# A change to a kernel

A Trainium2 kernel in Tile. Each change is traced through the code before it is run; then its result is given, and at the end why.

## The inputs

From the reference program:

~~~python
D_MODEL = 1024
BATCH = 1
SEQ = 512
DEPTH = 2
GRID_W = 64
CTX_LEN = 256
EPS = 1e-6
CONV_W = 3
W_GROUP = D_MODEL // 4
MIX_WIDTH = 4 * W_GROUP
S5_CH = 16
S5_GROUPS = W_GROUP // S5_CH
S5_STATE = 64
HY_ORDER = 2
HY_BANDS = 16
HY_EMB = 1 + 2 * HY_BANDS
HY_HIDDEN = 64
HY_TARGET = 1e-2
HY_FAST_PCT = 0.3
HY_SLOW_PCT = 1.5
RET_HEADS = 4
RET_DK = W_GROUP // RET_HEADS
RET_DV = W_GROUP // RET_HEADS
RET_CHUNK = 128
RET_ROPE_BASE = 10000.0
RET_DECAY_MIN_EXP = 5.0
RET_DECAY_MAX_EXP = 12.0
MLA_HEADS = 4
MLA_NOPE = 64
MLA_ROPE = 32
MLA_V = W_GROUP // MLA_HEADS
MLA_Q_RANK = 192
MLA_KV_RANK = 128
MLA_QK = MLA_NOPE + MLA_ROPE
Q_BLOCK = 128
ROPE_BASE = 10000.0
D_FF = 2816
OFF_HY = W_GROUP
OFF_RET = OFF_HY + 3 * W_GROUP
OFF_MLA = OFF_RET + 4 * W_GROUP
IN_WIDTH = OFF_MLA + MLA_Q_RANK + MLA_KV_RANK + MLA_ROPE
kernel_name = 'hybrid_parallel_heads_dit_block'
~~~

The reference program's inputs, by name, type and shape:

~~~text
x: float32 [1, 512, 1024]
c: float32 [1, 1024]
ctx: float32 [1, 256, 1024]
c_ctx: float32 [1024]
ada_w: float32 [2, 1024, 6144]
ada_b: float32 [2, 6144]
norm_g: float32 [2, 4, 1024]
w_in: float32 [2, 1024, 2400]
w_out: float32 [2, 1024, 1024]
s5_lam_re: float32 [2, 2, 16, 64]
s5_lam_im: float32 [2, 2, 16, 64]
s5_log_dt: float32 [2, 2, 16]
s5_b_re: float32 [2, 2, 16, 64, 16]
s5_b_im: float32 [2, 2, 16, 64, 16]
s5_c_re: float32 [2, 2, 16, 16, 64]
s5_c_im: float32 [2, 2, 16, 16, 64]
s5_d: float32 [2, 256]
s5_glu_w: float32 [2, 256, 256]
s5_glu_b: float32 [2, 256]
hy_conv_w: float32 [2, 3, 768]
hy_conv_b: float32 [2, 768]
hy_w1: float32 [2, 33, 64]
hy_b1: float32 [2, 64]
hy_w2: float32 [2, 64, 64]
hy_b2: float32 [2, 64]
hy_w3: float32 [2, 64, 1024]
hy_freq: float32 [2, 64]
hy_deltas: float32 [2, 1024]
hy_bias: float32 [2, 2, 256]
ret_decay_exp: float32 [2, 2, 4]
ret_gn_g: float32 [2, 256]
mla_q_norm_g: float32 [2, 192]
mla_kv_norm_g: float32 [2, 128]
mla_w_uq: float32 [2, 192, 384]
mla_w_ukv: float32 [2, 128, 512]
ffn_w_up: float32 [2, 1024, 5632]
ffn_conv_w: float32 [2, 3, 5632]
ffn_conv_b: float32 [2, 5632]
ffn_w_down: float32 [2, 2816, 1024]
~~~

## The kernel

This version passes the check below. Parts that the changes do not touch are left out, as marked.

~~~python
import math
from contextlib import ExitStack, contextmanager
import numpy as np
import concourse.bass as bass
import concourse.tile as tile
from concourse import mybir
from concourse._compat import with_exitstack
F32 = mybir.dt.float32
F32R = mybir.dt.float32r
I32 = mybir.dt.int32
AF = mybir.ActivationFunctionType
ALU = mybir.AluOpType
AX = mybir.AxisListType
PSUM = bass.MemoryType.PSUM
DRAM = bass.MemoryType.DRAM
L = 2
D = 1024
NC, NL = 256, 512
NT = NC + NL
KD = D // 128
DFF = 2816
NFF = DFF // 128
EPS = 1e-6
NCH = NT // 8
MAGIC = 12582912.0
TWO_PI = 6.283185
# ... lines 27 to 29 left out
FFG = [2, 4, 4, 4, 4, 4]
WPRIO = 300
W_BG0, W_BG1, W_ADA, W_J, W_B = (0, 1, 2, 3), 4, 1, 2, 2
REUSE = "pool"
P_BG, P_A, P_B, P_ADA = 0, 0, 0, 0
W_FF = 1
NMM = 4
def _c(a):
    return np.ascontiguousarray(a, dtype=np.float32)
def _dft_tables(n):
    n2 = 2 * n
    R = n2 // 128
# ... lines 42 to 55 left out
    nyq[:, 0] = alt
    fwd.append([cA0, cA4, sA0, sA4])
    wt = np.where(q == 0, 1.0, 2.0) / n2
    inv.append([(cA0 * wt).T, (sA0 * wt).T, (cA4 * 2 / n2).T, (sA4 * 2 / n2).T])
    spec = [[cA0, cA4, sA0, sA4, nyq]]
    sz = sA0.copy()
    sz[:, 0] = 0.0
    spec[0][2] = sz
    for r in range(1, h):
        w = 2 * np.pi * (R * q + r) * t1 / n2
        c, s = np.cos(w), np.sin(w)
        fwd.append([c, s, -s])
        inv.append([(c * 2 / n2).T, (s * 2 / n2).T, (-s * 2 / n2).T])
        spec.append([c, s, -s])
    tab = np.zeros((h, 128, 8, 128))
    sp = np.zeros((h, 128, 5, 128))
# ... lines 72 to 78 left out
def _consts():
    f = np.float32
    p = np.arange(128)
    out = {}
    out["ident"] = np.eye(128)
    out["sgn"] = np.where(p < 64, -1.0, 1.0)[:, None]
    m = np.arange(8)
# ... lines 86 to 103 left out
    out["rrope"] = np.stack([np.concatenate([c, c, c, c]), np.concatenate([-s, s, -s, s])], 1)
    row = np.repeat(np.arange(NL // 64), 64).astype(f)
    col = np.tile(np.arange(64), NL // 64).astype(f)
    ifr = (f(10000.0) ** (-np.arange(8, dtype=f) / f(8))).astype(f)
    ang = np.concatenate([row[:, None] * ifr, col[:, None] * ifr], -1)
    c, s = np.cos(ang).T, np.sin(ang).T
    out["mrope"] = np.stack([np.concatenate([c, c] * 4), np.concatenate([-s, s] * 4)], 1)
# ... lines 111 to 115 left out
def _pt(v):
    v = np.asarray(v)
    n = v.shape[-1] // 128
    return np.moveaxis(v.reshape(v.shape[:-1] + (n, 128)), -1, 0)
def _wtiles(w, nk):
    l, k, n = w.shape
    return _c(w.reshape(l, nk, 128, n // 128, 128).transpose(0, 3, 2, 1, 4))
def _layout(inp):
# ... lines 124 to 145 left out
    for g in FFG:
        blocks.append(wd[:, t0:t0 + g].transpose(0, 2, 3, 1, 4).reshape(L, 128, KD * g * 128))
        t0 += g
    o["w_down"] = _c(np.concatenate(blocks, -1))
# ... lines 150 to 169 left out
    def dup(v):
        v = v.transpose(3, 0, 1, 2)
        return np.concatenate([v, v], 0).reshape(128, L, 32)
    def pair(v):
        v = v.reshape(L, 2, 8, 2, 64).transpose(3, 4, 0, 1, 2)
        return v.reshape(128, L, 16)
# ... lines 176 to 192 left out
def tile_kernel(ctx, tc, I, out, dbg=None, upto=None):
    nc = tc.nc
    act, dve, pe, pool, sp = nc.scalar, nc.vector, nc.tensor, nc.gpsimd, nc.sync
    names = [0]
    def nm(s):
        names[0] += 1
        return f"{s}_{names[0]}"
    def new(p, shape, tag, dt=F32, **kw):
        return p.tile(list(shape), dt, tag=tag, name=nm(tag), **kw)
    def mkpool(name, **kw):
        return tc.tile_pool(name=nm(name), bufs=1, reuse_waits=REUSE, **kw)
    def tap(name, ap, a, b, k=None):
        if dbg is not None and name in dbg:
            d = dbg[name] if k is None else dbg[name][:, k]
            sp.dma_start(d[..., a:b], ap)
    con = ctx.enter_context(tc.tile_pool(name="con", bufs=1))
    dr = ctx.enter_context(tc.tile_pool(name="dr", bufs=1, space=DRAM))
    wp = ctx.enter_context(tc.tile_pool(name="wp", bufs=1))
    hp = ctx.enter_context(tc.tile_pool(name="hp", bufs=1))
    psp = ctx.enter_context(tc.tile_pool(name="psp", bufs=1, space=PSUM))
    def mm_ps():
        return new(psp, [128, 512], "mm", bufs=NMM)
    def sm_ps():
        return new(psp, [128, 512], "sm", bufs=8 - NMM)
    def st_tile(dt=F32):
        return new(wp, [128, NT], "st", dt, bufs=4)
    def cload(name, shape):
        t = new(con, shape, "c_" + name)
        sp.dma_start(t, I[name])
        return t
    ident = cload("k_ident", [128, 128])
    sgn = cload("k_sgn", [128, 1])
    ones = new(con, [128, 4], "ones")
    dve.memset(ones[:, 0:1], 1.0 / 32)
    dve.memset(ones[:, 1:2], 1.0 / 192)
    dve.memset(ones[:, 2:3], 1.0 / 128)
    dve.memset(ones[:, 3:4], 1.0)
    ones32 = new(con, [128, 32], "ones32")
    dve.memset(ones32, 1.0 / D)
    bones = new(con, [128, 2], "bones")
    dve.memset(bones, 0.0)
    dve.memset(bones[0:64, 0:1], 1.0 / 64)
    dve.memset(bones[64:128, 1:2], 1.0 / 64)
    ng = cload("norm_g", [128, L, 4, KD])
    adab = cload("ada_b", [128, L, 48])
    vec256 = cload("vec256", [128, L, 3, 2])
    hyv = cload("hy_v", [128, L, 6, 4])
    ffv = cload("ffn_v", [128, L, 44, 4])
    mlag = cload("mla_g", [128, L, 3])
    OFF, LEN = (0, NC), (NC, NL)
    SUBS = {0: [(0, 0)], 1: [(1, 0), (1, 256)]}
    def load_raw(src, n=1024):
        raw = new(wp, [128, 1024], "wr", bufs=3)
        sp.dma_start(raw[:, :n], src)
        return raw
    def split_w(raw, hi, lo):
        act.copy(hi, raw)
        dve.tensor_tensor(lo, raw, hi.bitcast(F32), ALU.subtract)
    def load_w(src):
        with tc.high_priority(offset=WPRIO):
            raw = load_raw(src)
            hi = new(wp, [128, 1024], "wh", F32R, bufs=3)
            lo = new(wp, [128, 1024], "wl", F32R, bufs=3)
            split_w(raw, hi, lo)
        return hi, lo
    def blk(w, n=128):
        return lambda k: (w[0][:, k * n:(k + 1) * n], w[1][:, k * n:(k + 1) * n])
    def passes(W, ks):
        n = len(ks)
        for i, k in enumerate(ks):
            wh, wl = W(k)
            yield wh, k, 0, i == 0, False
            yield wh, k, 1, False, False
            yield wl, k, 0, False, i == n - 1
    def dense(W, X, ks, segs, fine=False, outs=None):
        if outs is None:
            outs = {s: mm_ps()[:, :LEN[s]] for s in segs}
        if fine:
            for s in segs:
# ... lines 272 to 279 left out
    def of(H):
        return lambda k, s, j: H[s][j][:, k]
    def split(hi, lo, src):
        act.copy(hi, src)
        dve.tensor_tensor(lo, src, hi.bitcast(F32), ALU.subtract)
    def rsqrt_cols(p, src, n):
        v = new(p, [128, n], "rq_v")
        y = new(p, [128, n], "rq_y")
        a = new(p, [128, n], "rq_a")
        dve.tensor_scalar(v, src, EPS, None, ALU.add)
        dve.tensor_scalar(y.bitcast(I32), v.bitcast(I32), 1, 0x7FFFFFFF, ALU.logical_shift_right, ALU.bitwise_xor)
        dve.tensor_scalar(y, y, 2.0 ** -65.6, None, ALU.mult)
        for _ in range(3):
            dve.tensor_tensor(a, y, y, ALU.mult)
            dve.scalar_tensor_tensor(a, a, -0.5, v, ALU.mult, ALU.mult)
            dve.scalar_tensor_tensor(y, a, 1.5, y, ALU.add, ALU.mult)
        return y
    def rs_rows(p, items, chunks, w=1):
        ps = sm_ps()
        n = len(chunks) * w
        for i, c in enumerate(chunks):
            for j, (ap, rhs) in enumerate(items):
                pe.matmul(ps[:, i * w:(i + 1) * w], ap[:, c * 128:(c + 1) * 128], rhs,
                          start=(j == 0), stop=(j == len(items) - 1))
        return rsqrt_cols(p, ps[:, :n], n)
    def rs_bcast(ps, rs, cols):
        for i, c in enumerate(cols):
            pe.transpose(ps[:, i * 128:(i + 1) * 128], rs[:, c:c + 1].to_broadcast([128, 128]), ident)
    def conv3(u, outs, vw, segs):
        for s in segs:
            ps, o, m = outs[s], OFF[s], LEN[s]
            act.activation(u[:, o:o + m], ps, AF.Identity, bias=vw[:, 3:4], scale=vw[:, 1:2])
            dve.scalar_tensor_tensor(u[:, o + 1:o + m], ps[:, 0:m - 1], vw[:, 0:1], u[:, o + 1:o + m], ALU.mult, ALU.add)
            dve.scalar_tensor_tensor(u[:, o:o + m - 1], ps[:, 1:m], vw[:, 2:3], u[:, o:o + m - 1], ALU.mult, ALU.add)
    def dtile(shape, tag):
        return new(dr, shape, tag)
# ... lines 316 to 326 left out
    def ada_setup():
        c2 = new(con, [128, KD, 32], "ada_c")
        dve.memset(c2, 0.0)
        craw = new(con, [128, KD, 2], "ada_cr")
        sp.dma_start(craw, I["c"])
        act.activation(c2[:, :, 0:2], craw, AF.Silu)
        return c2
    mods = [(new(con, [128, 48, 2], f"mod{l}"), new(con, [128, 4, KD, 2], f"der{l}")) for l in range(L)]
    def ada(l, b):
        md, der = mods[l]
        ps = sm_ps()
        for k in range(KD):
            raws = []
            for h in range(2):
                raw = new(wp, [128, 1024], "ar", bufs=3)
                sp.dma_start(raw, I["ada_w"][l, b, k, h])
                raws.append(raw)
            for h in range(2):
                for j in range(2):
                    q = 32 * (2 * h + j)
                    pe.matmul(ps[q:q + 32], c2[:, k], raws[h][:, j * 512:(j + 1) * 512], start=(k == 0), stop=(k == KD - 1))
            yield
        row = new(wp, [128, 512], "ar", bufs=3)
        act.copy(row, ps)
        pt = sm_ps()
        for i in range(4):
            pe.transpose(pt[:, i * 128:(i + 1) * 128], row[:, i * 128:(i + 1) * 128], ident)
        for r in range(2):
            v = md[:, 16 * b:16 * b + 16, r].rearrange("p (j i) -> p i j", i=4)
            s = pt.rearrange("p (i j x) -> p i j x", i=4, x=32)[:, :, :, r]
            dve.tensor_tensor(v, s, adab[:, l, 16 * b:16 * b + 16].rearrange("p (j i) -> p i j", i=4), ALU.add)
        gb = lambda i: ng[:, l, i].unsqueeze(2).to_broadcast([128, KD, 2])
        if b == 0:
            dve.scalar_tensor_tensor(der[:, 0], md[:, 8:16], 1.0, gb(0), ALU.add, ALU.mult)
# ... lines 361 to 381 left out
    def sincos(ang, k, out_):
        dve.tensor_scalar(ang[:, 1], ang[:, 0], 0.25, None, ALU.add)
        dve.tensor_scalar(k, ang, MAGIC, MAGIC, ALU.add, ALU.subtract)
        dve.tensor_tensor(ang, ang, k, ALU.subtract)
        act.activation(out_, ang, AF.Sin, scale=TWO_PI)
    def s5_prep(l, p):
# ... lines 388 to 395 left out
        xr, tu = reduce_turns(p, lam, 32, "qa")
        bc8 = lambda ap: ap.unsqueeze(1).unsqueeze(3).to_broadcast([128, 2, 32, 8])
        p4 = pows.rearrange("p w (a b) -> p w a b", b=8)
        w4 = lambda ap: ap.rearrange("p (w a b) -> p w a b", w=2, b=8)
# ... lines 400 to 407 left out
        yield
        dve.tensor_tensor(trig, trig, mag.unsqueeze(1).to_broadcast([128, 2, 512]), ALU.mult)
        r8 = lambda ap: ap.rearrange("p (a b) -> p a b", b=8)
        A = [(trig[:, 1, 256 * w:256 * w + 256], trig[:, 0, 256 * w:256 * w + 256]) for w in range(2)]
        ar, ai = A[0]
# ... lines 413 to 421 left out
        dve.tensor_tensor(den, den, t0, ALU.add)
        dve.reciprocal(den, den)
        dve.tensor_tensor(cr, nr, lr, ALU.mult)
        dve.tensor_tensor(t0, ni, li, ALU.mult)
# ... lines 426 to 434 left out
        yield
        b16 = lambda ap: ap.unsqueeze(2).to_broadcast([128, 8, 16])
        pw4 = lambda ap, g: r8(ap)[:, g].unsqueeze(3).to_broadcast([128, 8, 8, 16])
        bm4 = lambda ap: ap.unsqueeze(2).to_broadcast([128, 8, 8, 16])
        for h in range(2):
            for d in (1, 0):
                g = slice(16 * d + 8 * h, 16 * d + 8 * h + 8)
                BC = new(p, [128, 4, 8, 16], "q_BC")
# ... lines 443 to 452 left out
                PB = new(p, [128, 8, 8, 16], "q_PB")
                pool.tensor_tensor(tp, pw4(ai, g), bm4(bb[:, 1]), ALU.mult)
                dve.tensor_tensor(PB, pw4(ar, g), bm4(bb[:, 0]), ALU.mult)
                dve.tensor_tensor(PB, PB, tp, ALU.add)
# ... lines 457 to 463 left out
                else:
                    ZB = new(p, [128, 8, 8, 16], "q_tp")
                    pool.memset(ZB[:, :, 0:7], 0.0)
                    act.copy(ZB[:, :, 7], b0)
                ps = sm_ps()
# ... lines 469 to 481 left out
                for q in range(2):
                    sb = new(p, [128, 512], "q_sb", bufs=2)
                    pt = sm_ps()
                    for i in range(4):
                        pe.transpose(pt[:, i * 128:(i + 1) * 128], fl(PB[:, 4 * q + i]), ident)
                    act.copy(sb, pt)
                    sp.dma_start(s5_SB[l][d][:, h * 1024 + q * 512:h * 1024 + (q + 1) * 512], sb)
                ca = new(p, [128, 8, 8, 16], "q_PB")
                tp = new(p, [128, 8, 8, 16], "q_tp")
                pool.tensor_tensor(tp, pw4(A[1][1], g), bm4(BC[:, 3]), ALU.mult)
                dve.tensor_tensor(ca, pw4(A[1][0], g), bm4(BC[:, 2]), ALU.mult)
                dve.tensor_tensor(ca, ca, tp, ALU.subtract)
# ... lines 494 to 550 left out
    def hy_spectra(l, p, n, nmx, dst):
        R = 2 * n // 128
# ... lines 553 to 562 left out
        def sine(ps, b, o):
            t = new(p, [64, 2, n], "y_kk")
            a, k = t[:, 0], t[:, 1]
            dve.tensor_scalar(a, ps, b, hs[:, 2:3], ALU.add, ALU.mult)
            dve.tensor_scalar(k, a, INV_2PI, MAGIC, ALU.mult, ALU.add)
            dve.tensor_scalar(k, k, MAGIC, None, ALU.subtract)
            for cw in (CW1, CW2, CW3):
                dve.scalar_tensor_tensor(a, k, -cw, a, ALU.mult, ALU.add)
            dve.tensor_scalar(a, a, 3.141592, -3.141592, ALU.min, ALU.max)
            act.activation(o, a, AF.Sin)
        h1 = new(p, [64, n], "y_win")
        h2 = new(p, [64, n], "y_h2")
        ps = sm_ps()
# ... lines 576 to 578 left out
        ps = sm_ps()
# ... lines 580 to 582 left out
        for o in range(2):
# ... lines 584 to 616 left out
            S = new(p, [128, T2, 256], "y_S")
# ... lines 618 to 622 left out
            for cl in range(R // 2):
# ... lines 624 to 626 left out
                B = lambda i: tb[:, i * 128:(i + 1) * 128]
# ... lines 628 to 649 left out
    def long_conv(p, z, n, nmx, K, o, tg):
        R = 2 * n // 128
        zo = z
        def al(nm_, shape):
            if nm_ == "pl":
                return st_tile()[:, :512].rearrange("p (a b) -> p a b", a=2)
            return new(p, shape, tg["o"], bufs=2)
        def pair():
            t = new(wp, [128, 1024], "wr", bufs=3).rearrange("p (x a b) -> p x a b", x=2, a=2)
            return t[:, 0], t[:, 1]
        gp = planes(al, z, R)
        Y = []
        def back(cl, B, ri):
            RE, IM = ri[:, 0], ri[:, 1]
            ps = sm_ps()
            f = ((4, RE, 5, IM), (6, RE, 7, IM)) if cl == 0 else ((3, RE, 5, IM), (4, RE, 3, IM))
            for dst, (b0, x0, b1, x1) in zip((ps[:, :256], ps[:, 256:]), f):
                pe.matmul(dst, B(b0), x0, start=True, stop=False)
                pe.matmul(dst, B(b1), x1, start=False, stop=True)
            y = new(p, [128, 2, 256], tg["y"], bufs=tg["ny"])
            act.copy(fl(y), ps)
            Y.append(y)
        pend = None
        for cl in range(R // 2):
            tb = new(wp, [128, 1024], "ar", bufs=3)
            sp.dma_start(tb, I["k_tab" + nmx][cl])
            B = lambda i, tb=tb: tb[:, i * 128:(i + 1) * 128]
# ... lines 677 to 679 left out
            P, Q = pl[:, 0], pl[:, 1]
# ... lines 681 to 699 left out
        if R == 4:
            A, B = Y
# ... lines 702 to 708 left out
        E, O = new(p, [128, 256], tg["o"], bufs=2), new(p, [128, 256], tg["o"], bufs=2)
# ... lines 710 to 726 left out
    def hyena(l, p, put, s, tg):
        n, t0, nmx = LEN[s], OFF[s], "cl"[s]
        K = hy_K[l] if s else hy_Kc
# ... lines 730 to 763 left out
    def s5_in(l, inproj):
        for i in range(2):
            o = inproj(i, (1, 0), True)
            t = st_tile().rearrange("p (j n) -> p j n", j=8)
            tv = t.rearrange("p j n -> p n j")
            act.copy(tv[:, 32:96], o[1].rearrange("p (n j) -> p n j", j=8))
            act.copy(tv[:, 0:32], o[0].rearrange("p (n j) -> p n j", j=8))
            u = s5_u[l][128 * i:128 * i + 128]
            sp.dma_start(u[:, :, 0:96], t)
            sp.dma_start(u[:, :, 96:128], t[:, :, 0:32])
    def s5_run(l, p, put, segs, busy):
# ... lines 775 to 777 left out
        U = new(p, [128, 16, 128], "A_U")
        T = new(p, [128, 16, 128], "A_T")
# ... lines 780 to 783 left out
        def states(qt, d):
            SB = new(p, [128, 4, 128], "A_SB", bufs=2)
            sp.dma_start(fl(SB), s5_SB[l][d][:, 512 * qt:512 * qt + 512])
            CA = new(p, [128, 4, 128], "A_CA", bufs=2)
# ... lines 788 to 792 left out
            for q in range(2):
                for r in range(2):
                    for e in range(2):
                        g = 2 * q + e
                        u = U[:, 4 * qt + g, 0:96] if d == 0 else U[:, 4 * qt + g, 127:31:-1]
                        pe.matmul(sv[64 * e:64 * e + 64, r, q * 96:(q + 1) * 96], SB[:, g, 64 * r:64 * r + 64], u,
                                  start=True, stop=True)
            cb = lambda i: rot[:, i:i + 1].to_broadcast([128, 2, 192])
            GT = new(p, [128, 2, 2, 192], "A_GT", bufs=2)
            HS = new(p, [128, 2, 2, 192], "A_HS", bufs=2)
            G, t, S = GT[:, 0], GT[:, 1], HS[:, 1]
            H = HS[:, 0].rearrange("p r (e n) -> p r e n", e=2)
# ... lines 805 to 811 left out
            tt(t, S, cb(0), ALU.mult)
            pool.memset(H[:, :, :, 0:1], 0.0)
            g2 = lambda ap: ap.rearrange("p (q n) -> p q n", q=2)[:, :, :95]
            for e in range(2):
                pr = slice(64 * e, 64 * e + 64)
                tt(H[0:64, :, e, 1:], g2(G[pr, 0]), g2(t[pr, 1]), ALU.subtract)
                tt(H[64:128, :, e, 1:], g2(G[pr, 1]), g2(t[pr, 0]), ALU.add)
            return qt, d, CA, H
        out_ = {}
        def outputs(qt, d, CA, H):
# ... lines 822 to 839 left out
            Y = out_["Y"]
            act.copy(Y[:, 4 * (qt % 2):4 * (qt % 2) + 4, n0:], yv[:, :, n0:])
            if qt % 2:
                for i in range(8):
                    sp.dma_start(yd[7 - i][:, 4 * qt - 4:4 * qt + 4, n0:], Y[16 * i:16 * i + 16, :, n0:])
        pend = None
        for qt in range(4):
            for d in range(2):
                a = states(qt, d)
                yield
                if pend:
                    outputs(*pend)
                    yield
                pend = a
        outputs(*pend)
        yield
        yr, un = [], []
        for i in range(2):
# ... lines 858 to 862 left out
            act.activation(t[:, :, n0:], t[:, :, n0:], AF.Gelu_apprx_tanh)
            yr.append(t)
            un.append(u.rearrange("p j n -> p (j n)"))
        gw = new(p, [128, 2, 256], "A_gw")
        sp.dma_start(gw, I["glu_w"][l])
# ... lines 868 to 870 left out
        for m in range(2):
# ... lines 872 to 880 left out
            for s in segs:
                put("cat5", m, s, un[m][:, OFF[s]:OFF[s] + LEN[s]])
            yield
    def ret_gamma(p):
        e = new(p, [128, 16], "g_e")
        sp.dma_start(e, I["rdec"])
        lg = new(con, [128, 2, 16], "lgam")
        t = [new(p, [128, 16], f"g_{i}") for i in range(5)]
        x, z, z2, s, m = t
        act.activation(x, e, AF.Exp, scale=-math.log(2.0))
        dve.tensor_scalar(z, x, -1.0, 2.0, ALU.mult, ALU.add)
        dve.reciprocal(z, z)
        dve.tensor_tensor(z, z, x, ALU.mult)
        dve.tensor_tensor(z2, z, z, ALU.mult)
# ... lines 895 to 908 left out
    def ret_rope(p, t, rr):
        sw = new(p, [128, NL], "r_sw")
        for b in range(4):
            act.copy(sw[32 * b:32 * b + 32], t[32 * (b ^ 1):32 * (b ^ 1) + 32, NC:])
        dve.tensor_tensor(sw, sw, rr[:, 1], ALU.mult)
        dve.tensor_tensor(t[:, NC:], t[:, NC:], rr[:, 0], ALU.mult)
        dve.tensor_tensor(t[:, NC:], t[:, NC:], sw, ALU.add)
    def ret(l, p, put, segs):
# ... lines 917 to 933 left out
        act.activation(fl(Dt), fl(Dt), AF.Exp)
        dve.tensor_tensor(Dt, Dt, ident.unsqueeze(1).to_broadcast([128, 4, 128]), ALU.add)
        zt = new(p, [128, 2, 4], "r_zt")
        for d, lg in ((0, lgf), (1, lgb)):
# ... lines 938 to 942 left out
        slot = lambda c: c if c else 6
        for pr in range(2):
            vt = new(p, [128, 6, 128], "A_Y")
            sp.dma_start(vt, vd[l][:, :, 128 * pr:128 * pr + 128])
            q, k = new(p, [128, NT], "A_GT", bufs=2), new(p, [128, NT], "A_GT", bufs=2)
            sp.dma_start(k, pd[l][10 + pr])
            sp.dma_start(q[:, s0:], pd[l][8 + pr][:, s0:])
            sg = new(p, [128, NT], "A_r0")
            sp.dma_start(sg[:, s0:], pd[l][14 + pr][:, s0:])
            kz = new(p, [128, 6, 2, 2, 64], "A_U")
            for c3 in range(2):
                pt = sm_ps()
                for c in range(3):
                    cc = 3 * c3 + c
                    pe.transpose(pt[:, c * 128:(c + 1) * 128], k[:, cc * 128:(cc + 1) * 128], ident)
                pv = pt[:, :384].rearrange("p (c h e) -> p c h e", c=3, h=2)
                for hh in range(2):
                    for d in range(2):
                        act.activation(kz[:, 3 * c3:3 * c3 + 3, hh, d], pv[:, :, hh], AF.Copy,
                                       scale=zt[:, d, 2 * pr + hh:2 * pr + hh + 1])
            qx = []
            for hh in range(2):
# ... lines 965 to 968 left out
                for d in range(2):
                    pool.tensor_tensor(t[64 * d:64 * d + 64, s0:].rearrange("p (c i) -> p c i", i=128), qv,
                                       xi[me, d, 2 * pr + hh].unsqueeze(1).to_broadcast([64, n, 128]), ALU.mult)
                qx.append(t)
            yield
            St = new(p, [128, 2, 7, 64], "A_gw")
            pool.memset(St[0:64, :, 6], 0.0)
            pool.memset(St[64:128, :, 1], 0.0)
            for hh in range(2):
                h = 2 * pr + hh
                ds = sm_ps().rearrange("p (s e) -> p s e", e=64)
                for c in range(6):
                    v = vt[:, c, hh * 64:hh * 64 + 64]
                    if c in (3, 4):
                        pe.matmul(ds[:, c], kz[:, c, hh].rearrange("p d e -> p (d e)"), v, start=True, stop=True)
# ... lines 984 to 995 left out
            for s in segs:
                c0, n = OFF[s] // 128, LEN[s]
                nch = n // 128
                cs = slice(OFF[s], OFF[s] + n)
                sts = []
                for hh in range(2):
# ... lines 1002 to 1007 left out
                    dve.tensor_tensor(st[:, :nch], ps[:, :n].rearrange("p (c i) -> p c i", i=128),
                                      Dt[:, 2 * pr + hh].unsqueeze(1).to_broadcast([128, nch, 128]), ALU.mult)
                    sts.append(st)
                yield
                po = sm_ps()
                for c in range(c0, c0 + nch):
                    oc = slice((c - c0) * 128, (c - c0 + 1) * 128)
                    for hh in range(2):
                        pe.matmul(po[64 * hh:64 * hh + 64, oc], St[:, hh, slot(c)], qx[hh][:, c * 128:(c + 1) * 128],
                                  start=True, stop=False)
                    for hh in range(2):
                        h = 2 * pr + hh
                        pe.matmul(po[64 * hh:64 * hh + 64, oc], vt[:, c, hh * 64:hh * 64 + 64], sts[hh][:, c - c0],
                                  start=False, stop=True)
                sq = new(p, [128, 512], "A_SB", bufs=2)
                og = new(p, [128, 512], "A_r1")
                act.activation(sq[:, :n], po[:, :n], AF.Square)
                act.activation(og[:, :n], po[:, :n], AF.Copy, scale=vec256[:, l, 2, pr:pr + 1])
                yield
                rs = rs_rows(p, [(sq, bones)], range(nch), w=2)
                e = new(p, [128, 4, 2, 64], "A_SB", bufs=2)
                pool.tensor_copy(e[:, :nch], rs.rearrange("p (a b) -> p a b", b=2).unsqueeze(3).to_broadcast([128, nch, 2, 64]))
                yield
                rb = sm_ps()
                for i in range(nch):
                    pe.transpose(rb[:, i * 128:(i + 1) * 128], fl(e[:, i]), ident)
                dve.tensor_tensor(og[:, :n], og[:, :n], sg[:, cs], ALU.mult)
                dve.tensor_tensor(og[:, :n], og[:, :n], rb[:, :n], ALU.mult)
                put("catr", pr, s, og[:, :n])
                yield
    def mla(l, p, put, segs, busy):
        full = 0 in segs
        s0 = 0 if full else NC
        sc = 96 ** -0.5
        P = []
        for i in (2, 0, 1):
            t = st_tile() if i == 2 else new(p, [128, NT], f"B_P{i}")
            z = s0 if i == 0 else 0
            sp.dma_start(t[:, z:], pd[l][16 + i][:, z:])
            P.append(t)
        P = [P[1], P[2], P[0]]
        wkq = new(wp, [128, 1024], "wr", bufs=3)
        wk = wkq[:, 0:512]
        sp.dma_start(wk, I["w_ukv"][l])
        wq = [wkq[:, 512:], new(wp, [64, 512], "wr", bufs=3)]
        sp.dma_start(wq[0], I["w_uq"][l, 0:128])
        sp.dma_start(wq[1], I["w_uq"][l, 128:192])
        mr = new(wp, [128, 2, NL], "ar", bufs=3)
        sp.dma_start(mr, I["k_mrope"])
        vt = new(p, [128, 6, 4, 65], "B_v")
        pool.memset(vt[:, :, :, 64:65], 1.0)
        sq = new(p, [128, NT], "B_Q", bufs=2)
        act.activation(sq, P[2], AF.Square)
        rk = rs_rows(p, [(sq, ones[:, 2:3])], range(6))
        def scale(t, r, g, rs, c0, z):
            for b in range(z, NT, 512):
                m = min(512, NT - b)
                ps = sm_ps()
                rs_bcast(ps, rs, range(b // 128 - c0, (b + m) // 128 - c0))
                dve.scalar_tensor_tensor(t[:r, b:b + m], t[:r, b:b + m], g, ps[:r, :m], ALU.mult, ALU.mult)
        scale(P[2], 128, mlag[:, l, 2:3], rk, 0, 0)
        kn = P[2]
        yield
        sq0, sq1 = new(p, [128, NT], "B_Q", bufs=2), new(p, [64, NT], "B_R", bufs=2)
        act.activation(sq0[:, s0:], P[0][:, s0:], AF.Square)
        act.activation(sq1[:, s0:], P[1][0:64, s0:], AF.Square)
        rq = rs_rows(p, [(sq0, ones[:, 1:2]), (sq1, ones[0:64, 1:2])], range(s0 // 128, 6))
        for i, r in ((0, 128), (1, 64)):
            scale(P[i], r, mlag[:r, l, i:i + 1], rq, s0 // 128, s0)
        yield
        for J2 in range(3):
            ps = sm_ps()
            for j in range(2):
                J = 2 * J2 + j
                pe.matmul(ps[:, j * 256:(j + 1) * 256], kn[:, 128 * J:128 * J + 128], wk[:, 256:512], start=True, stop=True)
            act.copy(vt[:, 2 * J2:2 * J2 + 2, :, 0:64], ps.rearrange("p (j h e) -> p j h e", j=2, h=4))
        kr = P[1]
        dve.tensor_tensor(kr[64:96, NC:], P[1][64:96, NC:], mr[64:96, 0], ALU.mult)
        t = new(p, [128, NL], "B_o", bufs=2)
        dve.tensor_tensor(t[64:96], P[1][96:128, NC:], mr[96:128, 1], ALU.mult)
        dve.tensor_tensor(kr[64:96, NC:], kr[64:96, NC:], t[64:96], ALU.add)
        krs = new(p, [128, NT], "B_kr", F32R)
        act.copy(krs[64:96], kr[64:96])
        dve.tensor_tensor(krs[0:32], kr[64:96], krs.bitcast(F32)[64:96], ALU.subtract)
        act.activation(krs[96:97], kr[96:97], AF.Copy, bias=1.0, scale=0.0)
        act.activation(krs[32:33], kr[32:33], AF.Copy, bias=0.0, scale=0.0)
        yield
        def qproj(m, s):
            ps = mm_ps()[:, :LEN[s]]
            c = slice(128 * m, 128 * m + 128)
            cs = slice(OFF[s], OFF[s] + LEN[s])
            pe.matmul(ps, wq[0][:, c], P[0][:, cs], start=True, stop=False)
            pe.matmul(ps, wq[1][:, c], P[1][0:64, cs], start=False, stop=True)
            return ps
        while busy():
            yield
        qr = st_tile()
        if full:
            act.copy(qr[:, 0:NC], qproj(2, 0))
        t = new(p, [128, NL], "B_o", bufs=2)
        dve.tensor_tensor(qr[:, NC:], qproj(2, 1), mr[:, 0], ALU.mult)
        dve.tensor_tensor(t, qproj(3, 1), mr[:, 1], ALU.mult)
        dve.tensor_tensor(qr[:, NC:], qr[:, NC:], t, ALU.add)
        qrh, qrl = st_tile(F32R), st_tile(F32R)
        split(qrh[:, s0:], qrl[:, s0:], qr[:, s0:])
        yield
        def hilo(dst, rows, cs, ps, src):
            act.copy(dst[0][rows, cs], ps[src])
            dve.tensor_tensor(dst[1][rows, cs], ps[src], dst[0].bitcast(F32)[rows, cs], ALU.subtract)
        def score(ps, a, b):
            pe.matmul(ps, a[0], b[0], start=True, stop=False)
            pe.matmul(ps, a[0], b[1], start=False, stop=False)
            pe.matmul(ps, a[1], b[0], start=False, stop=True)
        for pr in range(2):
            QK = []
            for hh in range(2):
                h = 2 * pr + hh
                Q = [new(p, [97, NT], t, F32R, bufs=2) for t in ("B_Q", "B_R")]
                K = [new(wp, [97, NT], t, F32R, bufs=3) for t in ("wh", "wl")]
                for x, y in zip(Q, (qrh, qrl)):
                    pool.dma_start(x[64:96, s0:], y[32 * h:32 * h + 32, s0:])
                for x, r in zip(K, (64, 0)):
                    pool.dma_start(x[64:97], krs[r:r + 33])
                QK.append((Q, K))
            for s in (1, 0):
                cs = slice(OFF[s], OFF[s] + LEN[s])
                kps = mm_ps()[:, :LEN[s]]
                pe.matmul(kps, wk[:, 128 * pr:128 * pr + 128], kn[:, cs], start=True, stop=True)
                for hh in range(2):
                    hilo(QK[hh][1], slice(0, 64), cs, kps, slice(64 * hh, 64 * hh + 64))
                if s in segs:
                    qps = qproj(pr, s)
                    for hh in range(2):
                        hilo(QK[hh][0], slice(0, 64), cs, qps, slice(64 * hh, 64 * hh + 64))
                yield
            for hh in range(2):
                Q, K = QK[hh]
                mx, mf = new(p, [128, 4, 2], "m_mx", bufs=2), new(p, [128, 6], "m_mf", bufs=2)
                for s in segs:
                    n, c0 = LEN[s], OFF[s] // 128
                    for c in range(n // 128):
                        qc = [x[0:96, OFF[s] + c * 128:OFF[s] + c * 128 + 128] for x in Q]
                        for j in ((0,) if s == 0 else (1, 0)):
                            ps = mm_ps()[:, :LEN[j]]
                            score(ps, qc, [x[0:96, OFF[j]:OFF[j] + LEN[j]] for x in K])
                            dve.tensor_reduce(mf[:, c:c + 1] if s == 0 else mx[:, c, j:j + 1], ps, AX.X, ALU.max)
                        if c % 2:
                            yield
                    if s == 1:
                        dve.tensor_reduce(mf[:, 2:6], mx, AX.X, ALU.max)
                yield
                for s in segs:
                    n, c0 = LEN[s], OFF[s] // 128
                    pm = sm_ps()
                    for c in range(n // 128):
                        pe.matmul(pm[0:1, c * 128:(c + 1) * 128], mf[:, c0 + c:c0 + c + 1], ident, start=True, stop=True)
                    cs = slice(OFF[s], OFF[s] + n)
                    act.mul(Q[0][96:97, cs], pm[0:1, :n], -1.0)
                    dve.scalar_tensor_tensor(Q[1][96:97, cs], pm[0:1, :n], -1.0, Q[0].bitcast(F32)[96:97, cs], ALU.mult, ALU.subtract)
            def finish(s, po, o):
                n, nc_ = LEN[s], LEN[s] // 128
                pc = sm_ps()
                for hh in range(2):
                    for b in range(0, n, 256):
                        row = new(con, [1, 256], "n_row", bufs=2)
                        act.copy(row, po[hh][64:65, b:b + 256])
                        for c in range(2):
                            i = 4 * hh + b // 128 + c
                            pe.matmul(pc[:, i:i + 1], row[:, c * 128:(c + 1) * 128], ones[0:1, 3:4], start=True, stop=True)
                rc = new(p, [128, 2, 4], "m_rc", bufs=2)
                dve.reciprocal(rc[:, :, :nc_], pc[:, 0:8].rearrange("p (h c) -> p h c", h=2)[:, :, :nc_])
                return s, rc, o
            def deliver(s, rc, o):
                n, nc_ = LEN[s], LEN[s] // 128
                pb = sm_ps()
                for c in range(nc_):
                    for hh in range(2):
                        pe.matmul(pb[64 * hh:64 * hh + 64, c * 128:(c + 1) * 128], rc[:, hh, c:c + 1].to_broadcast([128, 64]), ident,
                                  start=True, stop=True)
                dve.tensor_tensor(o[:, :n], o[:, :n], pb[:, :n], ALU.mult)
                put("catm", pr, s, o[:, :n])
            late = []
            def attend(s, hh, po, o, J, pT, nj):
                n = LEN[s]
                pe.matmul(po[hh][0:65, :n], vt[:, J, 2 * pr + hh], pT[:, :n], start=(J == 0), stop=(J == nj - 1))
                if J == nj - 1:
                    act.copy(o[64 * hh:64 * hh + 64, :n], po[hh][0:64, :n])
                    if hh:
                        late.append(finish(s, po, o))
            pend = []
            for s in segs:
                n = LEN[s]
                cs = slice(OFF[s], OFF[s] + n)
                o = new(p, [128, 512], "B_o", bufs=2)
                nj = 6 if s else 2
                po = []
                for hh in range(2):
                    Q, K = QK[hh]
                    po.append(sm_ps())
                    for J in range(nj):
                        ps = mm_ps()[:, :n]
                        score(ps, [x[:, J * 128:J * 128 + 128] for x in K], [x[:, cs] for x in Q])
                        pT = new(p, [128, 512], "B_p", bufs=4)
                        act.activation(pT[:, :n], ps, AF.Exp, scale=sc)
                        pend.append((s, hh, po, o, J, pT, nj))
                        if len(pend) > 2:
                            attend(*pend.pop(0))
                        if J % 2:
                            yield
                            if late:
                                deliver(*late.pop())
            while pend:
                attend(*pend.pop(0))
            yield
            for a in late:
                deliver(*a)
            yield
    class Rms:
        def __init__(self, p):
            self.p, self.ps, self.k = p, sm_ps(), 0
        def feed(self, sq):
            for i in range(sq.shape[1]):
                q = 32 * (self.k % 4)
                pe.matmul(self.ps[q:q + 32, :256], ones32, sq[:, i], start=(self.k < 4), stop=(self.k >= KD - 4))
                self.k += 1
        def done(self):
            row = new(con, [128, 256], "n_row", bufs=2)
            act.copy(row, self.ps[:, :256])
            pc = sm_ps()
            for i in range(2):
                pe.matmul(pc[:, i:i + 1], row[:, i * 128:(i + 1) * 128], ones[:, 0:1], start=True, stop=True)
            rs = rsqrt_cols(self.p, pc[:, :2], 2)
            ps = sm_ps()
            rs_bcast(ps, rs, range(2))
            return ps[:, :256]
    def norm_sums(p, x, t):
        rms = Rms(p)
        n = t[0].shape[1]
        for i in range(KD // n):
            act.activation(t[i], x[:, n * i:n * i + n], AF.Square)
            rms.feed(t[i])
        return rms.done()
    def norm_h(p, x, t, H, l, which, s, h):
        rb = norm_sums(p, x, t)
        for i in range(2):
            norm_half(x, rb, t[i], H, l, which, s, h, i)
    def norm_half(x, rb, t, H, l, which, s, h, i):
        md, der = mods[l]
        r = 1 if s == 0 else 0
        q = slice(h, h + 256)
        sh = md[:, 24 * which + 4 * i:24 * which + 4 * i + 4, r]
        g = der[:, 2 * which, 4 * i:4 * i + 4, r]
        hh, hl = H[s]
        ks = slice(4 * i, 4 * i + 4)
        if rb is not None:
            dve.tensor_tensor(t, x[:, ks], rb.unsqueeze(1).to_broadcast([128, 4, 256]), ALU.mult)
        for k in range(4):
            if rb is None and k % 2:
# ... lines 1266 to 1270 left out
    def halves(y):
        return y[:, 0:4], y[:, 4:8]
    def residual(p, x, y, rms, l, which, s, scaled):
# ... lines 1274 to 1276 left out
        g = der[:, 1 + 2 * which, :, r]
        for k4, eng in ((4, pool), (0, dve)):
            ks = slice(k4, k4 + 4)
            if scaled:
                dve.tensor_tensor(y[:, ks], y[:, ks], rb.unsqueeze(1).to_broadcast([128, 4, 256]), ALU.mult)
            else:
                for k in range(k4, k4 + 4):
                    dve.scalar_tensor_tensor(y[:, k], y[:, k], g[:, k:k + 1], rb, ALU.mult, ALU.mult)
            eng.tensor_tensor(x[:, ks], x[:, ks], y[:, ks], ALU.add)
    def htiles(segs):
        H = {}
        for s in segs:
            H[s] = tuple(new(hp, [128, KD, LEN[s]], f"H{s}{j}", F32R) for j in "hl")
        return H
    def run(g, n=None, pr=0):
        for _ in iter(int, 1) if n is None else range(n):
            try:
                if pr:
                    with tc.high_priority(offset=pr):
                        next(g)
                else:
                    next(g)
            except StopIteration:
                return False
        return True
    def weave(*gs):
        gs = list(gs)
        while gs:
            gs = [g for g in gs if run(*g)]
    c2 = ada_setup()
    lgam = None
    H = htiles((0, 1))
    for l in range(L):
# ... lines 1310 to 1312 left out
        def inproj(i, sg, fine=False):
            return dense(blk(load_w(fl(I["w_in"][l, i]))), of(H), range(KD), sg, fine)
        C = None
        KI = {"cat5": 0, "cath": 2, "catr": 4, "catm": 6}
        def put(name, i, s, ap):
            nonlocal C
            if C is None:
                assert not left
                C = htiles(segs)
            tap(f"{name}_{l}", ap, OFF[s], OFF[s] + LEN[s], i)
            k = KI[name] + i
            split(C[s][0][:, k], C[s][1][:, k], ap)
        def more():
            for b in (1, 2):
                yield from ada(l, b)
        ga = more()
        with ExitStack() as es:
# ... lines 1330 to 1333 left out
            if l == 0:
                pq = es.enter_context(mkpool("prep"))
                psx = es.enter_context(mkpool("spec"))
                def spectra():
                    yield from hy_spectra(0, psx, NC, "c", hy_Kc)
                    yield from hy_spectra(0, psx, NL, "l", hy_K[0])
                bg = [s5_prep(0, pq), spectra()]
                with mkpool("start") as px:
                    g0 = ada(0, 0)
                    X = []
                    for i, (s, h) in enumerate(subs):
                        x = new(px, [128, KD, 256], "x", bufs=3)
                        for k in range(0, KD, 4):
                            sp.dma_start(x[:, k:k + 4], I["x"][:, k:k + 4, OFF[s] + h:OFF[s] + h + 256])
                        X.append(x)
                    for x in X:
                        t = new(px, [128, 2, 256], "t")
                        rb = norm_sums(px, x, (t,) * 4)
                        for k in range(0, KD, 4):
                            dve.tensor_tensor(x[:, k:k + 4], x[:, k:k + 4], rb.unsqueeze(1).to_broadcast([128, 4, 256]), ALU.mult)
                    i = 0
                    while run(g0, 1):
# ... lines 1356 to 1363 left out
            def ip_hyena(i):
                u = st_tile()
                conv3(u, inproj(2 + i, segs), hyv[:, l, i], segs)
                sp.dma_start(pd[l][2 + i][:, s0:], u[:, s0:])
            def ip_copy(i, sg, fn=None, scale=None):
                o, t = inproj(i, sg), st_tile()
                for s in sg:
                    d = t[:, OFF[s]:OFF[s] + LEN[s]]
                    if fn is None:
                        act.activation(d, o[s], AF.Copy, scale=scale or 1.0)
                    else:
                        act.activation(d, o[s], fn)
                return t
            def ip_save(i, sg, **kw):
                t = ip_copy(i, sg, **kw)
                z = OFF[min(sg)]
                sp.dma_start(pd[l][i][:, z:], t[:, z:])
            def ip_rope(i, sg, scale):
                t = ip_copy(i, sg, scale=scale)
                ret_rope(pr_, t, rr)
                z = OFF[min(sg)]
                sp.dma_start(pd[l][i][:, z:], t[:, z:])
            def ip_v():
                W = [load_w(I["w_v"][l, i]) for i in range(2)]
                for J in range(6):
# ... lines 1389 to 1391 left out
                    for k in range(KD):
# ... lines 1393 to 1396 left out
                        pe.matmul(ps, lx[:, k], wh, start=False, stop=(k == KD - 1))
                    t = st_tile()[:, :256]
                    act.copy(t, ps)
                    sp.dma_start(vd[l][:, J], t)
# ... lines 1401 to 1413 left out
        with mkpool("mix") as p:
            def chain_a():
                yield from s5_run(l, p, put, segs, lambda: left)
                yield from ret(l, p, put, segs)
                if l == 0:
                    yield from hyena(l, p, put, 0, dict(o="A_CA", y="A_SB", ny=2, kt="A_GT", v="A_U", u="A_HS"))
            def chain_b():
                yield from mla(l, p, put, segs, lambda: left)
                yield from hyena(l, p, put, 1, dict(o="B_o", y="B_p", ny=4, kt="B_Q", v="B_v", u="B_R"))
            gA, gB = chain_a(), chain_b()
            while left:
                run(gA, W_J, P_A)
                run(gB, 1, P_B)
                run(ga, W_ADA, P_ADA)
                left.pop(0)()
            weave((gA, 1, P_A), (gB, W_B, P_B), (ga, 1, P_ADA))
        KO = (0, 1, 2, 3, 4, 5, 6, 7)
        with ExitStack() as es:
            with mkpool("T") as p:
                W = []
                for m in range(8):
                    if m < 3:
                        W.append(load_w(fl(I["w_out"][l, m])))
                        continue
                    with tc.high_priority(offset=WPRIO):
                        raw = load_raw(fl(I["w_out"][l, m]))
                        hi, lo = new(p, [128, 1024], "wo_h", F32R, bufs=5), new(p, [128, 1024], "wo_l", F32R, bufs=5)
                        split_w(raw, hi, lo)
                    W.append((hi, lo))
                H = {}
                for s, h in subs:
# ... lines 1445 to 1466 left out
            with mkpool("F") as p:
                y = new(p, [128, KD, NT], "y")
                def prep1():
                    yield from ada(1, 0)
                    with mkpool("ps") as pq:
                        yield from s5_prep(1, pq)
                    with mkpool("ph") as pq:
                        yield from hy_spectra(1, pq, NL, "l", hy_K[1])
                g = prep1() if l == 0 else iter(())
                t0, off = 0, 0
                for gi, gn in enumerate(FFG):
                    mid = []
                    for t in range(t0, t0 + gn):
                        uv = []
                        for w in range(2):
                            run(g, W_FF)
                            o = dense(blk(load_w(fl(I["w_up"][l, 2 * t + w]))), of(H), range(KD), segs, 2 * t + w < 4)
                            u = st_tile()
                            conv3(u, o, ffv[:, l, t + NFF * w], segs)
                            uv.append(u)
# ... lines 1487 to 1496 left out
                    X = lambda k, s, j: mid[k][j][:, OFF[s]:OFF[s] + LEN[s]]
                    for m in range(KD):
                        if m % per == 0:
                            W = load_w(I["w_down"][l][:, off + m * w:off + (m + per) * w])
# ... lines 1501 to 1519 left out
                with mkpool("E") as p2:
                    W = []
# ... lines 1522 to 1556 left out
                    H = Hn
def _build(nc, arrays, dbg=None, upto=None):
    I = {k: nc.dram_tensor("in_" + k, v.shape, mybir.dt.from_np(v.dtype), kind="ExternalInput").ap() for k, v in arrays.items()}
    out = nc.dram_tensor("out_x", [128, KD, NL], F32, kind="ExternalOutput").ap()
    with tile.TileContext(nc) as tc:
        tile_kernel(tc, I, out, dbg, upto)
def kernel(**inputs):
    import concourse.bacc as bacc
    from concourse.bass_utils import run_bass_kernel_spmd
    arrays = _layout(inputs)
    nc = bacc.Bacc("TRN2", target_bir_lowering=False, num_devices=1)
    _build(nc, arrays)
    r = run_bass_kernel_spmd(nc, [{"in_" + k: v for k, v in arrays.items()}], core_ids=[0])
    o = r.results[0]["out_x"]
    return np.ascontiguousarray(o.transpose(2, 1, 0).reshape(1, NL, D))
~~~

## The check

Each version is built for the chip and then run in the instruction-level simulator with its race detector on. The run must end, and the outputs must be finite and agree with the reference within bounds. A version can fail by a data race, a semaphore race, a deadlock, NaN or inf, wrong values, a read of memory that it has not written, or a refusal by the build. The simulator fills memory that was never written with NaN and refuses most reads of bytes that still belong to an earlier tile. Tile gives a tile its slot at its first write; tiles of one tag take their slots in the order in which the code first writes them, while other ready work may be reordered; a deadlock over slots is found when the kernel is built. The race detector takes semaphore waits and drains, with what follows from them, as order. Queue order serves between TensorE's matmuls and transposes, except in the row-tile case below; on another engine it does not order a compute instruction's write after an earlier compute instruction's read, whatever the distance. It also counts as data races, when nothing orders them, two engines on one PSUM bank and 32-partition quadrant, reads included; two matmuls from different row tiles of one tiling mode into one bank and quadrant; and two Pool instructions in which different Q7 cores both read or both write the same 16 partitions, the cores being counted from each operand's start partition. A wait on an engine's compute instruction covers its earlier compute instructions. Most reads of SBUF or PSUM bytes last written under another tensor's name are refused, padding included.

## Change 1, to the kernel above

~~~diff
--- before.py
+++ after.py
@@ -229,6 +229,8 @@
     dve.memset(ones[:, 3:4], 1.0)
     ones32 = new(con, [128, 32], "ones32")
     dve.memset(ones32, 1.0 / D)
+    ones64 = new(con, [128, 64], "ones64")
+    dve.memset(ones64, 1.0)
     bones = new(con, [128, 2], "bones")
     dve.memset(bones, 0.0)
     dve.memset(bones[0:64, 0:1], 1.0 / 64)
@@ -1054,8 +1056,7 @@
         sp.dma_start(wq[1], I["w_uq"][l, 128:192])
         mr = new(wp, [128, 2, NL], "ar", bufs=3)
         sp.dma_start(mr, I["k_mrope"])
-        vt = new(p, [128, 6, 4, 65], "B_v")
-        pool.memset(vt[:, :, :, 64:65], 1.0)
+        vt = new(p, [128, 6, 4, 64], "B_v")
         sq = new(p, [128, NT], "B_Q", bufs=2)
         act.activation(sq, P[2], AF.Square)
         rk = rs_rows(p, [(sq, ones[:, 2:3])], range(6))
@@ -1080,7 +1081,7 @@
             for j in range(2):
                 J = 2 * J2 + j
                 pe.matmul(ps[:, j * 256:(j + 1) * 256], kn[:, 128 * J:128 * J + 128], wk[:, 256:512], start=True, stop=True)
-            act.copy(vt[:, 2 * J2:2 * J2 + 2, :, 0:64], ps.rearrange("p (j h e) -> p j h e", j=2, h=4))
+            act.copy(vt[:, 2 * J2:2 * J2 + 2], ps.rearrange("p (j h e) -> p j h e", j=2, h=4))
         kr = P[1]
         dve.tensor_tensor(kr[64:96, NC:], P[1][64:96, NC:], mr[64:96, 0], ALU.mult)
         t = new(p, [128, NL], "B_o", bufs=2)
@@ -1164,63 +1165,45 @@
                     cs = slice(OFF[s], OFF[s] + n)
                     act.mul(Q[0][96:97, cs], pm[0:1, :n], -1.0)
                     dve.scalar_tensor_tensor(Q[1][96:97, cs], pm[0:1, :n], -1.0, Q[0].bitcast(F32)[96:97, cs], ALU.mult, ALU.subtract)
-            def finish(s, po, o):
-                n, nc_ = LEN[s], LEN[s] // 128
-                pc = sm_ps()
+            def attend(s, J, nj, pTs, po, acc):
+                n = LEN[s]
                 for hh in range(2):
-                    for b in range(0, n, 256):
-                        row = new(con, [1, 256], "n_row", bufs=2)
-                        act.copy(row, po[hh][64:65, b:b + 256])
-                        for c in range(2):
-                            i = 4 * hh + b // 128 + c
-                            pe.matmul(pc[:, i:i + 1], row[:, c * 128:(c + 1) * 128], ones[0:1, 3:4], start=True, stop=True)
-                rc = new(p, [128, 2, 4], "m_rc", bufs=2)
-                dve.reciprocal(rc[:, :, :nc_], pc[:, 0:8].rearrange("p (h c) -> p h c", h=2)[:, :, :nc_])
-                return s, rc, o
-            def deliver(s, rc, o):
-                n, nc_ = LEN[s], LEN[s] // 128
-                pb = sm_ps()
-                for c in range(nc_):
-                    for hh in range(2):
-                        pe.matmul(pb[64 * hh:64 * hh + 64, c * 128:(c + 1) * 128], rc[:, hh, c:c + 1].to_broadcast([128, 64]), ident,
-                                  start=True, stop=True)
-                dve.tensor_tensor(o[:, :n], o[:, :n], pb[:, :n], ALU.mult)
+                    pe.matmul(po[64 * hh:64 * hh + 64, :n], vt[:, J, 2 * pr + hh], pTs[hh][:, :n], start=(J == 0), stop=(J == nj - 1))
+                if J < nj - 1:
+                    return
+                ps = sm_ps()
+                for hh in range(2):
+                    pe.matmul(ps[64 * hh:64 * hh + 64, :n], ones64, acc[hh][:, :n], start=True, stop=True)
+                o = new(p, [128, 512], "B_o", bufs=2)
+                dve.reciprocal(o[:, :n], ps[:, :n])
+                dve.tensor_tensor(o[:, :n], po[:, :n], o[:, :n], ALU.mult)
                 put("catm", pr, s, o[:, :n])
-            late = []
-            def attend(s, hh, po, o, J, pT, nj):
-                n = LEN[s]
-                pe.matmul(po[hh][0:65, :n], vt[:, J, 2 * pr + hh], pT[:, :n], start=(J == 0), stop=(J == nj - 1))
-                if J == nj - 1:
-                    act.copy(o[64 * hh:64 * hh + 64, :n], po[hh][0:64, :n])
-                    if hh:
-                        late.append(finish(s, po, o))
             pend = []
             for s in segs:
                 n = LEN[s]
                 cs = slice(OFF[s], OFF[s] + n)
-                o = new(p, [128, 512], "B_o", bufs=2)
                 nj = 6 if s else 2
-                po = []
-                for hh in range(2):
-                    Q, K = QK[hh]
-                    po.append(sm_ps())
-                    for J in range(nj):
+                po = sm_ps()
+                acc = [st_tile() for _ in range(2)]
+                for J in range(nj):
+                    pTs = []
+                    for hh in range(2):
+                        Q, K = QK[hh]
                         ps = mm_ps()[:, :n]
                         score(ps, [x[:, J * 128:J * 128 + 128] for x in K], [x[:, cs] for x in Q])
                         pT = new(p, [128, 512], "B_p", bufs=4)
                         act.activation(pT[:, :n], ps, AF.Exp, scale=sc)
-                        pend.append((s, hh, po, o, J, pT, nj))
-                        if len(pend) > 2:
-                            attend(*pend.pop(0))
-                        if J % 2:
-                            yield
-                            if late:
-                                deliver(*late.pop())
+                        pTs.append(pT)
+                    if J:
+                        for hh in range(2):
+                            pool.tensor_tensor(acc[hh][:, :n], (acc if J > 1 else old)[hh][:, :n], pTs[hh][:, :n], ALU.add)
+                    old = pTs
+                    pend.append((s, J, nj, pTs, po, acc))
+                    if len(pend) > 1:
+                        attend(*pend.pop(0))
+                    yield
             while pend:
                 attend(*pend.pop(0))
-            yield
-            for a in late:
-                deliver(*a)
             yield
     class Rms:
         def __init__(self, p):
~~~

### Trace

1. The hunks, in order.
 - Setup: a new constant `ones64`, [128, 64] F32 in `con`, memset to 1.0 on VectorE.
 - `vt`, tag "B_v": shape goes from [128, 6, 4, 65] to [128, 6, 4, 64], and the Pool memset of column 64 goes.
 - The copy into `vt` now fills whole heads.
 - `finish`, `deliver`, `late`, `n_row` in mla, and "m_rc" go. `attend` now handles both heads of one J, writes `po[64*hh:...]` in one "sm" bank, and at the last J sums `acc` with `ones64` into a second "sm" bank, takes the reciprocal, multiplies and calls `put`.
 - Main loop: J outside, hh inside. `acc = [st_tile() for _ in range(2)]` draws on tag "st". Pool adds pT tiles into `acc`, and "B_o" is first written in `attend`.

2. `ones64`: it is 256 bytes per partition, written whole before any matmul reads it, and Tile makes the wait. As lhsT it is [128, 64] against `acc[hh][:, :n]` of 128 rows, so the output is 64 partitions. That fits the slice `ps[64 * hh:64 * hh + 64, :n]`. Closed.

3. `vt`: does anything still read column 64? The only reader is `vt[:, J, 2 * pr + hh]`, now [128, 64]. For J2 = 0, 1, 2 the copies fill J = 0..5, all four heads, 64 columns each. Every byte read is written under this name, and the removed memset has no remaining reader.

4. `po` bank: heads 0 and 1 write partitions 0-63 and 64-127 of one bank. Could the `start` of head 1 clear head 0's written-bits? The Trainium skill's PSUM page states that the zero region is the bank times the quadrants written, so quadrants 2-3 do not disturb 0-1. Both use K=128 rows, so they are not different row tiles. The groups stay apart.

5. The arithmetic of `acc`. J=0: no add, `old = pTs`. J=1: `acc = old + pTs`, which is pT0 + pT1. J=2..5: `acc += pTs`. For s=0, nj=2, one add at J=1. The add for J = nj-1 precedes the `attend` that reads `acc`, since `pend` holds one entry and the last is popped after the loop. Pool operands are all SBUF (`acc`, `pT`), which the GpSimd rule allows. The sum covers 128 key rows per tile, and `ones64` folds the partitions and repeats the total over 64 rows. The values are right.

6. `reciprocal` reads PSUM `ps` and writes SBUF `o`; the next instruction has one PSUM input, `po`, and one SBUF input, `o`. The limit of one PSUM tensor input is kept.

7. Tag "st" has `bufs=4` in `st_tile`. How many of its tiles live in mla when `acc` asks for two?
 - `t = st_tile() if i == 2`: appended first, and after `P = [P[1], P[2], P[0]]` it is `P[2]`, then `kn = P[2]`.
 - `qr = st_tile()`.
 - `qrh, qrl = st_tile(F32R), st_tile(F32R)`.
 That makes four: kn, qr, qrh, qrl. The loop had no st tile of its own before the change.

8. When does each end? `qr` is last read by `split(qrh[:, s0:], qrl[:, s0:], qr[:, s0:])`, so its slot becomes free. `qrh` and `qrl` are read by `pool.dma_start(x[64:96, s0:], y[32 * h:32 * h + 32, s0:])` for h = 0..3, so their last readers are in pr=1. `kn` is read by `pe.matmul(kps, wk[:, 128 * pr:128 * pr + 128], kn[:, cs], ...)`, last in pr=1. In pr=0, then, at most one slot can become free for `acc`, and two are asked for. Any st tile held by the other chain only takes more.

9. First writes go in code order. With pr=0, the first s, J=1: the Pool add to `acc[0]` takes qr's slot. The add to `acc[1]` needs a second slot. `acc[0]` itself is read only by the `ones64` matmul in the final `attend` and is rightly held. So `acc[1]` waits for kn, qrh or qrl, whose last readers are pr=1 instructions.

10. Can the scheduler run those pr=1 instructions early, since other ready work may be reordered? Test qrh and qrl first. Their readers in pr=1 write `Q`, tags "B_Q" and "B_R", `bufs=2`. Both slots hold pr=0's Q for hh = 0 and 1, which the pr=0 scores read to the last J of the last s. So the pr=1 Q writes need all pr=0 scores of both heads done.

11. Can pr=0's scores finish without `acc[1]`? Each score's `ps` is freed by the Exp into a `pT`, tag "B_p", `bufs=4`. Take s=1, nj=6: J=0 and J=1 fill the four slots. The hh=0 tiles are released by their `attend` matmuls and the adds to `acc[0]`. The hh=1 tiles, pT(0,1) and pT(1,1), are read by the add to `acc[1]`, which has no slot, so they stay. Two slots come free: J=2 takes them. pT(2,0) can be added to `acc[0]`, so one more comes free, for pT(3,0); pT(2,1) waits on `acc[1]`. After pT(3,0) goes, pT(3,1) takes the last. All four slots now hold hh=1 tiles (J = 0..3), and J=4 cannot start its Exp. Up to four more scores may sit in the "mm" banks, but 12 scores and their Exps cannot complete.

12. If s=0 comes first, with nj=2: `acc[0]` ends with one add and the `ones64` matmul, so its slot can go to `acc[1]`.

13. Can `kn` be freed early? Its pr=1 readers write `kps = mm_ps()`, tag "mm", `bufs=4`, first written in code order after every pr=0 score's `ps`. Some of those scores cannot get a bank, since the four banks wait on Exps that wait on "B_p". So the `kps` matmuls of pr=1 do not get a bank either. That third exit is shut too.

14. The cycle is therefore: `acc[1]` -> a slot of st -> pr=1 reads of kn, qrh or qrl -> pr=0's scores done (B_Q/B_R slots, mm order) -> B_p slots -> the adds to `acc[1]`. Priorities do not change it, as each edge is a slot or a data need.

15. Remaining places. "sm" takes one `po` and one `ps` per s in place of four, which is lighter. "B_o" is first written at the reciprocal and released by `put`'s split. `n_row` remains in use by `Rms.done`. The bodies left out (s5_run, planes, hyena) might also use st, but they cannot give slots beyond the four.

16. Weighing: arithmetic, PSUM regions and operand rules hold. The one fault is the slot cycle on tag "st", which every schedule meets at the second accumulator of pr=0. The forecast is that the build finds a deadlock over slots before any value is computed.

Verdict before the run: it deadlocks (chance of passing: 3 in 100).

### Result

The version deadlocked.

~~~text
DeadlockException: Deadlock detected!
Tile wh_774_3838 (needed by I-3842, InstDMACopy from kernel.py::1131) is waiting for a slot of tag 'wh' of pool 'wp' (bufs=3); all of that tag's slots are held by wh_642_3276, wh_646_3284, wh_770_3830.
Tile wl_775_3839 (needed by I-3843, InstDMACopy from kernel.py::1131) is waiting for a slot of tag 'wl' of pool 'wp' (bufs=3); all of that tag's slots are held by wl_643_3277, wl_647_3285, wl_771_3831.
Tile B_Q_768_3828 (needed by I-3832, InstDMACopy from kernel.py::1129) is waiting for a slot of tag 'B_Q' of pool 'mix_506' (bufs=2); all of that tag's slots are held by B_Q_640_3274, B_Q_644_3282.
Tile B_R_769_3829 (needed by I-3833, InstDMACopy from kernel.py::1129) is waiting for a slot of tag 'B_R' of pool 'mix_506' (bufs=2); all of that tag's slots are held by B_R_641_3275, B_R_645_3283.
Tile A_r0_860_4203 (needed by I-4204, InstDMACopy from kernel.py::953) is waiting for a slot of tag 'A_r0' of pool 'mix_506' (bufs=1); all of that tag's slots are held by A_r0_736_3681.
Tile st_703_3553 (needed by I-3593, InstTensorTensor from kernel.py::1199) is waiting for a slot of tag 'st' of pool 'wp' (bufs=4); all of that tag's slots are held by st_521_2488, st_638_3270, st_639_3271, st_702_3552.
Tile A_GT_859_4200 (needed by I-4201, InstDMACopy from kernel.py::950) is waiting for a slot of tag 'A_GT' of pool 'mix_506' (bufs=2); all of that tag's slots are held by A_GT_734_3677, A_GT_735_3678.
Tile ar_930_4483 (needed by I-4484, InstDMACopy from kernel.py::677) is waiting for a slot of tag 'ar' of pool 'wp' (bufs=3); all of that tag's slots are held by ar_898_4368, ar_909_4411, ar_917_4436.
Tile A_gw_879_4269 (needed by I-4270, InstMemset from kernel.py::977) is waiting for a slot of tag 'A_gw' of pool 'mix_506' (bufs=1); all of that tag's slots are held by A_gw_755_3747.
[cut]
~~~

## Trying a fix

Step 14's cycle is the fault. The message has `st_703` at the Pool add waiting behind `st_521`, `st_638`, `st_639` and `st_702`, likely `kn`, `qrh`, `qrl` and `acc[0]`. A repair must house both accumulators outside "st". Tag "wh" has three slots and two `K` tiles per pair.

~~~diff
--- before.py
+++ after.py
@@ -1185,5 +1185,6 @@
                 nj = 6 if s else 2
                 po = sm_ps()
-                acc = [st_tile() for _ in range(2)]
+                sums = new(wp, [128, 1024], "wh", bufs=3)
+                acc = [sums[:, 0:512], sums[:, 512:1024]]
                 for J in range(nj):
                     pTs = []
~~~

One "wh" tile of 4 KiB fills the existing slot size and holds both sums. In code order two `K` tiles plus one `sums` tile make three: the last `attend` of one segment precedes the J=1 add of the next, and pr=1 asks for `K` later. "B_p" peaks at four. Risks are a left-out user of "wh" in the mix phase, and the space of `ones64`, 256 bytes against 96 saved in "B_v", in a later pool. Chance of passing: 85 in 100.

The patched version passed the check.

The run confirms that the build orders every instruction and that the values pass; the patched version was not run on a chip. The patch cures the fault and keeps all that the change set out to do. It gives up the third "wh" slot during attention, which the first `K` tile of `pr` = 1 (`wh_770` in the message) could otherwise take. "A repair must house both accumulators outside" is too strong: a larger `bufs` in `st_tile` is another repair to try, space permitting; it was not run. That no left-out line needs the slot was a guess.

## Why change 1 failed

The deciding rule is the check's: a tile gets its slot at its first write, in code order within its tag, and a wait for a slot must not lead back to that tile. Before the change the attention loop drew nothing from "st", so `kn`, `qrh` and `qrl` could stay until `pr` = 1 with no wait on them from `pr` = 0. A chip is not harmed: the build stops while the instructions are being ordered, so nothing reaches a chip.

The trace in hindsight. The forecast was right, by the true cause; steps 7 to 10 decided it, and the message's holders match them.

Step 5: "the last is popped after the loop" holds only for the last segment; with two, the first segment's last entry is popped at the next segment's J=0, which still comes after its adds.

Step 9: "`acc[0]` itself is read only by the `ones64` matmul": the Pool adds with J > 1 read it too.

Step 11: "12 scores and their Exps cannot complete". By its own count 8 Exps run and four more scores fit the four "mm" banks, so all 12 scores of s=1 alone can complete; only the Exps cannot.

Step 13: "Some of those scores cannot get a bank" fails likewise for s=1 alone and holds with both segments (16 scores).

Step 14's cycle is thus shown only for a layer with both; the lines that set `segs` are left out. The result settles that the exit through "B_Q" and "B_R" was shut. The patched version passed, so the rest of the change carried no fault that the check finds.

To carry over. When a change draws new long-lived tiles from a shared tag, list the tiles still live in it, find each one's last reader, and check whether that reader waits, through other tags, on the new tile. Count the buffers for every segment, not one.
